# A change to a kernel

A Trainium2 kernel in raw Bass. Each change is traced through the code before it is run; then its result is given, and at the end why.

## The inputs

From the reference program:

~~~python
D_MODEL = 1024
BATCH = 1
SEQ = 128
DEPTH = 2
DEC_BATCH = 1
DEC_SEQ = 512
PAST_LEN = 128
GRID_W = 64
EPS = 1e-6
Q_BLOCK = 128
ROPE_BASE = 10000.0
CHUNK = 128
SG_WIDTH = 512
SG_GROUPS = 8
SG_GROUP_DIM = SG_WIDTH // SG_GROUPS
DIFF_HEADS = 4
DIFF_HEAD_DIM = 64
DIFF_WIDTH = DIFF_HEADS * 2 * DIFF_HEAD_DIM
NA_HEADS = 8
NA_HEAD_DIM = 64
NA_WIDTH = NA_HEADS * NA_HEAD_DIM
NA_WIN_R = 8
NA_WIN_C = 16
FNET_GROUPS = 4
FNET_WIDTH = D_MODEL
FNET_GROUP_DIM = FNET_WIDTH // FNET_GROUPS
N_BRANCH = 4
IN_SIZES = (SG_WIDTH, SG_WIDTH, SG_WIDTH,
            DIFF_WIDTH, DIFF_WIDTH, DIFF_WIDTH, DIFF_WIDTH,
            NA_WIDTH, NA_WIDTH, NA_WIDTH, NA_WIDTH,
            FNET_WIDTH, N_BRANCH * D_MODEL)
IN_WIDTH = sum(IN_SIZES)
IN_SPLITS = tuple(int(v) for v in np.cumsum(IN_SIZES)[:-1])
kernel_name = "hybrid_diffusion_gated_branches_step"
~~~

## The kernel

This version passes the check below. Parts that the changes do not touch are left out, as marked.

~~~python
from contextlib import ExitStack
import concourse.bass as bass
from concourse import mybir
F32 = mybir.dt.float32
F32R = mybir.dt.float32r
ALU = mybir.AluOpType
ACT = mybir.ActivationFunctionType
AX_X = mybir.AxisListType.X
P = 128
D_MODEL = 1024
DEPTH = 2
SEQ = 128
DEC = 512
NTOK = DEC + SEQ
TILES = NTOK // P
KT = D_MODEL // P
# ... lines 17 to 19 left out
SLOT = 1024
# ... lines 21 to 26 left out
FOLDED = NYQ + SEQ
# ... lines 28 to 33 left out
NEG = -1.0e30
WIN = 256
SPAN = WIN + P
SHRINK, CLAMP, OVERFLOW = 2.0 ** -8, 2.0 ** 58, 2.0 ** 112
SIGNALS = {
# ... lines 39 to 87 left out
    ("TP", "diff", True): {"atready": 1, "tpready": 1},
    ("PV", "diff", True): {"pvfree": 1, "pvready": 1},
    ("NR", 0): {"chain": 3},
    ("M", 0): {"dready": 1, "free": 1},
    ("NR", 1): {"chain": 3, "epsd": 1, "powd": 1},
# ... lines 93 to 99 stand in the diff
    ("F", "nq"): {"dready": 1, "free": 1},
    ("F", "nk"): {"dready": 1, "free": 1},
    ("S", "na", True, 0): {"expd": 1, "nmax": 1, "sready": 1},
    ("S", "na", False, 0): {"expd": 1, "nmax": 1, "sadd": 1, "sready": 1},
# ... lines 104 to 139 left out
def interleave(units, fillers):
    out, put, at, places = [], 0, 0, units.count(None)
# ... lines 142 to 155 left out
def differential():
    units = [(f, 0, t) for f in range(4) for t in range(TILES)]
    out, late = [], []
    for u, (f, hh, t) in enumerate(units):
# ... lines 160 to 167 left out
        late = []
        if f and t < 3:
            out.append(("NR", "diff", f - 1, t))
        if f and t == 3:
            late = [("YT", "diff", f - 1)]
    u = len(units) - 1
    out += [("TP", "diff", u, *units[u]), ("PV", "diff", u, *units[u])] + late
# ... lines 175 to 196 stand in the diff
    s = []
    dm = iter([("DM", n) for n in range(DEFERRED)] if l == 0 else [])
    some = lambda n: [d for _, d in zip(range(n), dm)]
# ... lines 200 to 209 left out
    rest = interleave(differential(), parts([("F", "dgate", f) for f in range(4)] + branch(0)))
    before = rest.index(("P", 0, 2))
    for n, step in enumerate(rest):
        s.append(step)
# ... lines 214 to 220 stand in the diff
            between += [("F", n, f + 1) for n in ("nq", "nk", "nv")] + [("VT", f + 1)]
        between += [("F", "ngate", f)]
    s += interleave(neighbourhood(), parts(between + branch(1))) + [("VO", "nv"), ("KO",)]
    s += [("FENCE",), ("LFN",), ("MODG",)]
# ... lines 225 to 237 left out
def plan():
# ... lines 239 to 249 left out
    V = lambda *pj: [("T", "sgv", p, j) for p, j in pj]
# ... lines 251 to 309 left out
class Plan:
    def __init__(self):
        self.seq = plan()
        self.steps = [s for _, s in self.seq]
        self.layer = [l for l, _ in self.seq]
        self.at = {(l, s): i for i, (l, s) in enumerate(self.seq)}
# ... lines 316 to 321 left out
        for i, (l, step) in enumerate(self.seq):
# ... lines 323 to 368 left out
        self.unit = {(s[0], s[1], s[2]): s for s in self.steps if s[0] in ("S", "TP", "PV")}
        self.before, total = [], {}
# ... lines 371 to 378 left out
        step = self.steps[i]
# ... lines 380 to 384 left out
    def signals(self, i):
        out = dict(SIGNALS.get(variant(self.steps[i]), {}))
# ... lines 387 to 400 stand in the diff
class Count:
    def __init__(self):
        self.i, self.mine, self.passed = 0, {}, {}
    def at(self, i):
# ... lines 405 to 408 left out
    def before(self, name):
        return PLAN.before[self.i].get(name, 0)
    def step(self, name, step=None, k=None, layer=None):
        layer = PLAN.layer[self.i] if layer is None else layer
        i = self.i if step is None else PLAN.at[layer, step]
        return PLAN.before[i].get(name, 0) + (PLAN.signals(i).get(name, 0) if k is None else k)
# ... lines 415 to 420 left out
def program(nc, A, O):
    with ExitStack() as ctx:
        def sb(name, shape, dt=F32):
            return ctx.enter_context(nc.sbuf_tensor(name, shape, dt))
# ... lines 425 to 438 left out
        whi = sb("whi", [P, SPLITS, SLOT], F32R)
        wlo = sb("wlo", [P, SPLITS, SLOT], F32R)
        z = sb("z", [P, NTOK])
        gate_m = sb("gate_m", [P, 2, NTOK])
# ... lines 443 to 448 stand in the diff
        amul = sb("amul", [P, KT, 2])
        ggate = sb("ggate", [P, KT, 2])
        bmod = sb("bmod", [P, DEPTH, MODS])
        gpre = sb("gpre", [P, DEPTH, KT])
        gpost = sb("gpost", [P, DEPTH, KT])
# ... lines 454 to 480 left out
        QT, KTt, cK, V, cV = (R1[n] for n in ("QT", "KTt", "cK", "V", "cV"))
        tabs, AB, ABn, Vs = (R1[n] for n in ("tabs", "AB", "ABn", "Vs"))
        stage2, lamv, G, Pm, AT, yb, qr, rt = (R2[n] for n in ("stage2", "lamv", "G", "Pm", "AT", "yb", "qr", "rt"))
        ropeC, ropeS, nko, EO, fgate = (R2[n] for n in ("ropeC", "ropeS", "nko", "EO", "fgate"))
        grow, xres, diag, junk = R1["grow"], R2["xres"], R2["diag"], R2["junk"]
# ... lines 486 to 499 left out
        both = diag[:].rearrange("p k c -> p (k c)")
        less, more = both[:, 0:FOLDED], both[:, 512:512 + FOLDED]
        def tab(name, rows=P):
            return tabs[0:rows, TABS[name]]
        def pos(name):
# ... lines 505 to 512 stand in the diff
            return ps[:, 2 * b:2 * b + 2, 0:HALF]
        def dflat(b, n=NTOK):
# ... lines 515 to 526 left out
        def _(sp):
            for j in range(4):
                sp.dma_start(staged(j), A["w_mod"][:, j, :]).then_inc(sems["wm12"], 16)
            for j in range(TILES):
                sp.dma_start(X[:, j, :], A["x_sample"][j * P:(j + 1) * P, :] if j < 4 else A["x_prompt"]).then_inc(sems[f"xload{j}"], 16)
            count = Count()
            def load_entry(e):
# ... lines 534 to 538 left out
                        sp.wait_ge(sems["dmod"], 2 * (n + 1))
                sp.dma_start(raw[:, e % RAWS, :], A["wstream"][e]).then_inc(sems[f"raw{e % RAWS}"], 16)
            for j in range(4, 4 + len(FIRST)):
# ... lines 542 to 548 stand in the diff
                sp.dma_start(dst, src).then_inc(sems["pro"], 16)
            for e in range(RAWS, len(PLAN.stream)):
                load_entry(e)
# ... lines 552 to 554 left out
        def _(pool):
# ... lines 556 to 601 left out
        def _(act_e):
# ... lines 603 to 615 left out
            if True:
# ... lines 617 to 625 left out
                def load(dst, src, name="load"):
                    act_e.dma_start(dst, src).then_inc(sems[name], 16)
# ... lines 628 to 633 left out
                for i, (layer, step) in enumerate(PLAN.seq):
# ... lines 635 to 648 left out
                            act_e.wait_ge(sems["yout"], count.step("yout", ("Yb", j), layer=layer - 1))
# ... lines 650 to 655 left out
                    elif kind == "H":
# ... lines 657 to 660 left out
                        act_e.wait_ge(sems["chain"], count.step("chain", ("MOD",)))
# ... lines 662 to 664 left out
                        for k in range(4):
                            ins = act_e.activation(h3[:, k, :], ps[:, 5 + 2 * j % 3, k * P:(k + 1) * P], ACT.Identity,
                                                   bias=modv[:, k, c:c + 1], scale=amul[:, k, c:c + 1])
# ... lines 668 to 672 left out
                    elif kind == "HK":
# ... lines 674 to 683 left out
                        act_e.activation(hT[:, 0, k, :], h[:, 0:NTOK], ACT.Copy).then_inc(sems["hhi"], 1)
# ... lines 685 to 689 left out
                    elif kind == "LSG":
                        act_e.wait_ge(sems["htp"], count.before("htp"))
                        if layer:
                            act_e.wait_ge(sems["store"], count.before("store"))
# ... lines 694 to 696 left out
                    elif kind == "LAT":
                        load(cK[:], A["cache_dk"][layer])
                        load(cV[:], A["cache_dv"][layer])
                        load(ropeC[:], A["rope_c"])
                        load(ropeS[:], A["rope_s"])
# ... lines 702 to 708 stand in the diff
                        j = step[1]
                        act_e.wait_ge(sems["tready"], count.step("tready", ("T", "sgv", 3, j)) if layer else
                                      count.step("tready", ("TK", KT - 1), j + 1))
                        squares(ps[:, j, :], junk[:, 0:512], ss[:, 1, j:j + 1])
                    elif kind == "QT":
                        dst, j = (QT, KTt)[step[1] == "dk"], step[2]
# ... lines 715 to 721 left out
                    elif kind == "VO":
                        if step[1] == "nv":
                            act_e.wait_ge(sems[PLAN.free(layer, ("VT", 3))], count.step(PLAN.free(layer, ("VT", 3)), ("VT", 3)))
                        load(O["new_diff_v" if step[1] == "dv" else "new_na_v"][layer], V[:, 4, :], "store")
                    elif kind == "KO":
                        act_e.wait_ge(sems["qtready"], count.step("qtready"))
                        act_e.activation(nko[:], ps[:, 6, :], ACT.Copy).then_inc(sems["kout"], 1)
                        act_e.wait_ge(sems["kout"], count.own("kout"))
                        load(O["new_na_k"][layer], nko[:], "store")
                    elif kind == "F":
                        name, f = step[1], step[2]
                        act_e.wait_ge(sems["dready"], count.step("dready"))
                        if name in ("nq", "nk", "nv"):
                            dst = {"nq": QT, "nk": KTt, "nv": G}[name]
                            scale = 0.125 if name == "nq" else 1.0
                            grid = by_columns(dst[:, f, 0:DEC])
# ... lines 738 to 747 left out
                        elif name != "sgu":
                            if name == "sgg":
                                dst = sgate[:, f % 2, :]
                                if f >= 2:
                                    act_e.wait_ge(sems["zfull"], count.step("zfull", ("SG", f - 2)))
                            elif name == "fgate":
                                dst = fgate[:, f % 2, :]
                                if f >= 2:
                                    act_e.wait_ge(sems["zfull"], count.step("zfull", ("FB", f // 2 - 1)))
                            else:
                                dst = G[:, f, :]
                            act_e.activation(halves(dst), dsplit(b), ACT.Tanh, scale=0.5).then_inc(sems["tanhd"], 1)
# ... lines 760 to 766 left out
                    elif kind == "FB":
# ... lines 768 to 770 left out
                            act_e.wait_ge(sems["chain"], count.step("chain", ("FB", g - 1), 2))
                        act_e.activation(Vs[:], ps[:, 2 * b + 1, 0:FOLDED], ACT.Copy).then_inc(sems["vcopied"], 1)
                        act_e.wait_ge(sems["vcopied"], count.own("vcopied"))
                        for half in range(2):
# ... lines 775 to 783 stand in the diff
                        if name == "diff":
                            n = P if t == 4 else NTOK
                            dst, src = Pm[:, slot, 0:n], scores[:, 0:n]
                        else:
                            n = P if t == 4 else SPAN
                            dst, src = near[:, u % 2, 0:n], ps[:, 4 + u % 2, 0:n]
                            if u >= 4:
                                act_e.wait_ge(sems["stat"], count.step("stat", PLAN.unit["PV", name, u - 4]))
                        if u >= 2:
                            act_e.wait_ge(sems["tpready"], count.step("tpready", PLAN.unit["TP", name, u - 2]))
                        act_e.wait_ge(sems["nmax"], count.step("nmax"))
                        act_e.activation(dst, src, ACT.Exp,
                                         bias=nmax[:, slot:slot + 1], accum_out=esum[:, slot:slot + 1]).then_inc(sems["expd"], 1)
                        act_e.wait_ge(sems["expd"], count.own("expd"))
                    elif kind == "TP":
                        _, name, u, f, hh, t = step
                        n = P if t == 4 else NTOK if name == "diff" else SPAN
                        src = turned[:, 0:n] if name == "diff" else ps[:, 6 + u % 2, 0:n]
# ... lines 802 to 808 stand in the diff
                        act_e.wait_ge(sems["dready"], count.step("dready"))
                        if m >= 2:
                            last = ("P", step[1], m - 2)
# ... lines 812 to 817 left out
                    elif kind == "MX":
                        k = step[1]
                        act_e.wait_ge(sems["mixd"], count.step("mixd", ("P", 3, k)))
# ... lines 821 to 823 left out
                    elif kind == "GR":
                        act_e.wait_ge(sems["dready"], count.step("dready"))
                        act_e.activation(grow[:, step[1], :], dflat(PLAN.buf[i], 1024), ACT.Copy).then_inc(sems[f"free{b}"], 1)
                        act_e.wait_ge(sems[f"free{b}"], count.own(f"free{b}"))
                    elif kind == "LEND":
                        names = ("x_sample", "x_prompt") if layer == 0 else ("y_sample", "y_prompt")
                        if layer:
                            act_e.wait_ge(sems["store"], count.step("store", ("Yb", TILES - 1), layer=layer - 1))
                        of = A if layer == 0 else O
# ... lines 833 to 844 left out
                        act_e.wait_ge(sems["yout"], count.step("yout"))
# ... lines 846 to 849 left out
        def _(dve):
# ... lines 851 to 867 left out
            if True:
# ... lines 869 to 873 left out
                for i, (layer, step) in enumerate(PLAN.seq):
# ... lines 875 to 885 left out
                                          ALU.add).then_inc(sems["chain"], 1)
                        dve.wait_ge(sems["chain"], count.own("chain"))
                        dve.scalar_tensor_tensor(amul[:], modv[:, KT:2 * KT, :], 1.0,
                                                 gpre[:, layer, :].unsqueeze(2).to_broadcast([P, KT, 2]), ALU.add, ALU.mult).then_inc(sems["chain"], 1)
                        dve.wait_ge(sems["chain"], count.own("chain"))
# ... lines 891 to 893 left out
                                          bmod[:, layer, 2 * KT:3 * KT].unsqueeze(2).to_broadcast([P, KT, 2]), ALU.add).then_inc(sems["chain"], 1)
                        dve.wait_ge(sems["chain"], count.own("chain"))
                        dve.tensor_tensor(ggate[:], modv[:, 2 * KT:3 * KT, :],
                                          gpost[:, layer, :].unsqueeze(2).to_broadcast([P, KT, 2]), ALU.mult).then_inc(sems["chain"], 1)
                        dve.wait_ge(sems["chain"], count.own("chain"))
# ... lines 899 to 905 left out
                    elif kind == "DK":
# ... lines 907 to 912 left out
                        if k == 0:
                            dve.wait_ge(sems["modready"], 1)
                            dve.tensor_tensor(modv[:, 0:4, :], ps[:, 5, 0:8].rearrange("p (k c) -> p k c", c=2),
                                              bmod[:, 0, 0:4].unsqueeze(2).to_broadcast([P, 4, 2]), ALU.add).then_inc(sems["modk"], 1)
# ... lines 917 to 920 left out
                            dve.wait_ge(sems["modk"], count.own("modk"))
                        dve.scalar_tensor_tensor(amul[:, k, :], mods[:, 0, 2 * (KT + k):2 * (KT + k) + 2], bmod1[:, k:k + 1],
# ... lines 923 to 929 stand in the diff
                                                         1.0, 0.0, ALU.mult, ALU.add, lam[:, l, 2 + n:3 + n]).then_inc(sems["lamdot"], 1)
                                dve.wait_ge(sems["lamdot"], 2 * l + n + 1)
                        dve.wait_ge(sems["lamexp"], 1)
                        for l in range(DEPTH):
                            dve.tensor_tensor(lam[:, l, 6:7], lam[:, l, 1:2], lam[:, l, 0:1], ALU.subtract).then_inc(sems["chain"], 1)
                            dve.wait_ge(sems["chain"], count.own("chain"))
                            dve.tensor_tensor(lam[:, l, 6:7], lam[:, l, 6:7], lam[:, l, 4:5], ALU.subtract).then_inc(sems["chain"], 1)
                            dve.wait_ge(sems["chain"], count.own("chain"))
                            dve.tensor_scalar(subln[:, l:l + 1], subln[:, l:l + 1], lam[:, l, 5:6], 0.5, ALU.mult, ALU.mult).then_inc(sems["chain"], 1)
                            dve.wait_ge(sems["chain"], count.own("chain"))
# ... lines 940 to 971 left out
                        dve.wait_ge(sems["load"], count.step("load", ("LSG",)))
# ... lines 973 to 985 left out
                            dve.wait_ge(sems["load"], count.step("load", ("LAT",)))
# ... lines 987 to 1007 left out
                                                  ropeC[:, j, :].unsqueeze(1).to_broadcast([P, 8, DH]), ALU.mult).then_inc(sems["chain"], 1)
                                dve.wait_ge(sems["chain"], count.own("chain"))
# ... lines 1010 to 1020 left out
                                        ins.then_inc(sems["chain"], 1)
                                        dve.wait_ge(sems["chain"], count.own("chain"))
                                dve.tensor_tensor(qr[:, j, :], rt[:, 0, :], rt[:, 1, :], ALU.add).then_inc(sems["rope"], 1)
                                dve.wait_ge(sems["rope"], count.own("rope"))
                    elif kind == "F":
                        name, f = step[1], step[2]
                        if name in ("dgate", "ngate", "sgg", "fgate"):
                            dst = {"sgg": sgate[:, f % 2, :], "fgate": fgate[:, f % 2, :]}.get(name, G[:, f % 4, :])
# ... lines 1029 to 1032 left out
                        elif name == "sgu":
# ... lines 1034 to 1036 left out
                            dst = halves(sgate[:, f % 2, :])
                            dve.scalar_tensor_tensor(dst, dsplit(b), 0.5, dst, ALU.mult, ALU.mult).then_inc(sems[f"free{b}"], 1)
# ... lines 1039 to 1044 left out
                    elif kind == "SG":
                        f = step[1]
                        dve.wait_ge(sems["dready"], count.step("dready"))
                        dve.tensor_tensor(z[:].rearrange("p (n t) -> p n t", n=TILES),
                                          dflat(b).rearrange("p (n t) -> p n t", n=TILES),
                                          bsb[:, f, :].unsqueeze(1).to_broadcast([P, TILES, P]), ALU.add).then_inc(sems[f"free{b}"], 1)
                        dve.wait_ge(sems[f"free{b}"], count.own(f"free{b}"))
                        last = ("F", "sgu", f)
                        dve.wait_ge(sems[PLAN.free(layer, last)], count.step(PLAN.free(layer, last), last))
                        dve.tensor_tensor(z[:], z[:], sgate[:, f % 2, :], ALU.mult).then_inc(sems["zfull"], 1)
# ... lines 1055 to 1064 stand in the diff
                        if name == "diff":
# ... lines 1066 to 1075 stand in the diff
                        dve.wait_ge(sems["nmax"], count.own("nmax"))
                        if m == 1:
                            n, slot, r = P if t == 4 else NTOK, 2 * u % 4, u % 4 * 2
                            dve.wait_ge(sems["expd"], count.step("expd"))
                            dve.reciprocal(rsum[:, r:r + 2], esum[:, slot:slot + 2]).then_inc(sems["stat"], 1)
                            dve.wait_ge(sems["stat"], count.own("stat"))
                            if True:
                                dve.scalar_tensor_tensor(comb_c[:, 0:1], rsum[:, r + 1:r + 2], lam[:, layer, 6:7],
                                                         esum[:, slot:slot + 1], ALU.mult, ALU.mult).then_inc(sems["chain"], 1)
                                dve.wait_ge(sems["chain"], count.own("chain"))
# ... lines 1086 to 1088 left out
                    elif kind == "PV":
                        _, name, u, f, hh, t = step
                        r = (u % 4) * 2
                        if f >= 2 and t in (0, 4):
                            dve.wait_ge(sems["dready"], count.step("dready", ("YT", name, f - 2)))
                        if name == "na":
                            dve.wait_ge(sems["expd"], count.step("expd", PLAN.unit["S", name, u]))
                            dve.reciprocal(rsum[:, r:r + 1], esum[:, u % 4:u % 4 + 1]).then_inc(sems["stat"], 1)
                            dve.wait_ge(sems["stat"], count.own("stat"))
                        dve.wait_ge(sems["pvready"], count.step("pvready"))
                        if name == "diff":
                            dve.tensor_scalar(yb[:, f % 2, t, :], out_pv, rsum[:, r:r + 1], None, ALU.mult).then_inc(sems["pvfree"], 1)
                            dve.wait_ge(sems["pvfree"], count.own("pvfree"))
                        else:
                            dve.tensor_scalar(yb[:, f % 2, t, hh * 64:hh * 64 + 64], ps[:, 6 + u % 2, SPAN:SPAN + 64],
                                              rsum[:, r:r + 1], 0.5, ALU.mult, ALU.mult).then_inc(sems["pvfree"], 1)
                            dve.wait_ge(sems["pvfree"], count.own("pvfree"))
# ... lines 1106 to 1110 left out
                            dve.tensor_scalar(z3, y3, SHRINK, CLAMP, ALU.mult, ALU.min).then_inc(sems["chain"], 1)
                            dve.wait_ge(sems["chain"], count.own("chain"))
                            dve.tensor_scalar(z3, z3, -CLAMP, None, ALU.max).then_inc(sems["chain"], 1)
                            dve.wait_ge(sems["chain"], count.own("chain"))
                            dve.tensor_tensor(z[:], z[:], z[:], ALU.mult).then_inc(sems["chain"], 1)
                            dve.wait_ge(sems["chain"], count.own("chain"))
                        elif part == 1:
                            dve.tensor_reduce(ss[:, 0, 0:TILES], z3, AX_X, ALU.add).then_inc(sems["chain"], 1)
                            dve.wait_ge(sems["chain"], count.own("chain"))
                            dve.tensor_scalar(finite[:, 0:TILES], ss[:, 0, 0:TILES], OVERFLOW, None, ALU.is_lt).then_inc(sems["chain"], 1)
                            dve.wait_ge(sems["chain"], count.own("chain"))
                            dve.tensor_scalar(ss[:, 0, 0:TILES], ss[:, 0, 0:TILES], OVERFLOW, 1.0 / (SHRINK * SHRINK * P),
                                              ALU.min, ALU.mult).then_inc(sems["chain"], 1)
                            dve.wait_ge(sems["chain"], count.own("chain"))
# ... lines 1125 to 1128 left out
                            dve.tensor_tensor(rstd[:, 0:TILES], rstd[:, 0:TILES], finite[:, 0:TILES], ALU.mult).then_inc(sems["chain"], 1)
                            dve.wait_ge(sems["chain"], count.own("chain"))
# ... lines 1131 to 1141 left out
                                              ALU.mult).then_inc(sems["chain"], 1)
                            dve.wait_ge(sems["chain"], count.own("chain"))
# ... lines 1144 to 1149 left out
                            dve.wait_ge(sems["load"], count.step("load", ("LFN",)))
# ... lines 1151 to 1153 left out
                                              ALU.add).then_inc(sems["chain"], 1)
# ... lines 1155 to 1180 left out
                    elif kind == "FB":
                        g = step[1]
                        dve.wait_ge(sems["vcopied"], count.step("vcopied"))
                        U, row = ps[:, 2 * b, 0:FOLDED], ps[0:1, 4 + g % 2, 0:FOLDED]
# ... lines 1185 to 1247 left out
        def _(pe):
# ... lines 1249 to 1259 left out
            if True:
# ... lines 1261 to 1265 left out
                for i, (layer, step) in enumerate(PLAN.seq):
# ... lines 1267 to 1279 left out
                    if kind == "H":
                        j = step[1]
                        pe.wait_ge(sems["xn"], count.step("xn", ("Xb", j)))
                        for a in range(2):
# ... lines 1284 to 1286 left out
                            for k in range(4):
                                at = (4 * a + k) * P
# ... lines 1289 to 1315 left out
                    elif kind == "T" and len(step) == 4:
                        _, name, part, j = step
# ... lines 1318 to 1354 left out
                    elif kind in ("F", "M", "P", "PART"):
                        whole = step[1] if kind == "PART" else step
                        small = whole[0] == "P" and whole[1] < 3
                        src, base, at, ks = (act if whole[0] == "P" else hT), 0, 0, KT
                        if small:
                            base, at, ks = 4 * (whole[1] % 2), 4 * (whole[2] % 2), 4
# ... lines 1361 to 1374 left out
                    elif kind == "SG":
                        f = step[1]
                        if f == 0:
                            pe.wait_ge(sems["load"], count.step("load", ("LSG",)))
                            pe.wait_ge(sems["tfree"], count.before("tfree"))
# ... lines 1380 to 1385 left out
                    elif kind == "QT":
# ... lines 1387 to 1391 left out
                        if PLAN.before[i].get("qtfree", 0) >= 2:
                            pe.wait_ge(sems["qtfree"], PLAN.before[i]["qtfree"] - (0 if j == 0 else 1))
# ... lines 1394 to 1396 left out
                    elif kind == "KO":
                        pe.wait_ge(sems["atready"], count.before("atready"))
                        pe.wait_ge(sems["pvfree"], count.before("pvfree"))
                        for f in range(4):
                            ins = pe.transpose(ps[:, 6, f * P:(f + 1) * P], KTt[:, f, DEC:NTOK], ident[:])
# ... lines 1402 to 1411 stand in the diff
                            if name == "diff":
                                pe.wait_ge(sems["load"], count.step("load", ("LAT",)))
                            else:
                                pe.wait_ge(sems["bias"], count.step("bias", ("E", 0)))
                        if name == "na" and t == 4 and hh == 0:
                            for last in (("F", "nq", f), ("F", "nk", f)):
                                pe.wait_ge(sems[PLAN.free(layer, last)], count.step(PLAN.free(layer, last), last))
# ... lines 1419 to 1433 stand in the diff
                            pe.matmul(scores[:, 0:DEC], q, KTt[row:row + 64, f, 0:DEC], start=True, stop=True)
                            ins = pe.matmul(scores[:, DEC:NTOK], q, cK[row:row + 64, f, :], start=True, stop=True)
                        ins.then_inc(sems["sready"], 1)
                    elif kind == "TP":
                        _, name, u, f, hh, t = step
                        slot = (2 * u) % 4 if name == "diff" else u % 2
                        if name == "diff":
                            pe.wait_ge(sems["comb"], count.step("comb", ("S", name, u, f, hh, t, 1)))
                        else:
                            pe.wait_ge(sems["expd"], count.step("expd", ("S", name, u, f, hh, t, 0)))
                        if name == "na" and u >= 2:
# ... lines 1445 to 1452 stand in the diff
                        ins.then_inc(sems["tpready"], 1)
                    elif kind == "PV":
                        _, name, u, f, hh, t = step
                        wide = P if name == "diff" else 64
                        c0 = f * P + hh * 64
                        pe.wait_ge(sems["atready"], count.step("atready", ("TP", name, u, f, hh, t)))
# ... lines 1459 to 1468 stand in the diff
                        f = step[1]
                        last = ("F", "nv", f)
# ... lines 1471 to 1474 left out
                    elif kind == "YT":
                        f = step[2]
                        if step[1] == "diff":
                            pe.wait_ge(sems["nrm"], count.step("nrm", ("NR", "diff", f, 2)))
                        else:
                            pe.wait_ge(sems["pvfree"], count.before("pvfree"))
                        for t in range(TILES):
                            at = t * P + 64 if step[1] == "na" and t < 4 else t * P
# ... lines 1483 to 1532 left out
def constants(np):
# ... lines 1534 to 1559 left out
                       ("alt", alt[None]), ("pick", np.eye(P, GROUPS)), ("sign", sign)):
        tabs[:, TABS[name]] = part
    _, dc, inside = window(np)
# ... lines 1563 to 1569 stand in the diff
    }
def window(np):
    q, k = np.arange(P), np.arange(WIN)
# ... lines 1573 to 1576 left out
    dc, inside = [], []
# ... lines 1578 to 1617 left out
def kernel(**inputs):
# ... lines 1619 to 1636 left out
    wide = x["w_mod"][0, :, 0:512].reshape(KT, P, 512).transpose(1, 0, 2).reshape(P, 4, SLOT)
# ... lines 1638 to 1649 left out
    dr, dc, _ = window(np)
# ... lines 1651 to 1653 left out
    A = {k: nc.dram_tensor(f"in_{k}", arrays[f"in_{k}"].shape, F32, kind="ExternalInput").ap() for k in a}
    outs = {"y_prompt": (SEQ, D_MODEL), "y_sample": (DEC, D_MODEL), "new_diff_k": (DEPTH, SEQ, 512),
            "new_diff_v": (DEPTH, SEQ, 512), "new_na_k": (DEPTH, SEQ, 512), "new_na_v": (DEPTH, SEQ, 512)}
    O = {k: nc.dram_tensor(f"out_{k}", s, F32, kind="ExternalOutput").ap() for k, s in outs.items()}
# ... lines 1658 to 1663 left out
~~~

## The check

Each version is built for the chip and then run in the instruction-level simulator with its race detector on. The run must end, and the outputs must be finite and agree with the reference within bounds. A version can fail by a data race, a semaphore race, a deadlock, NaN or inf, wrong values, a read of memory that it has not written, or a refusal by the build. The simulator fills memory that was never written with NaN and refuses most reads of bytes that still belong to an earlier tile.

## Change 1, to the kernel above

~~~diff
--- before.py
+++ after.py
@@ -93,7 +93,7 @@
     ("NR", 2): {"chain": 1, "nrm": 5},
     ("P", 0): {"dready": 1, "free": 1},
     ("YT", "diff"): {"acthi": 1, "actlo": 1, "dready": 1, "free": 1},
-    ("LNA",): {"load": 48},
+    ("LNA",): {"load": 32},
     ("F", "nv"): {"dready": 1, "free": 1},
     ("VT",): {"dready": 1, "free": 1},
     ("E",): {"bias": 1, "bload": 16},
@@ -175,22 +175,25 @@
     out += [("NR", "diff", 3, p) for p in range(3)]
     return out + [None] * 3 + [("YT", "diff", 3)]
 def neighbourhood():
-    units = [(f, hh, t) for f in range(4) for hh in range(2) for t in [4, 0, 1, 2, 3]]
+    units = [(f, hh, t) for f in range(4) for t in [4, 0, 1, 2, 3] for hh in range(2)]
+    both = lambda kind, u: [(kind, "na", n, *units[n]) for n in (u, u + 1)]
     out, late = [], []
-    for u, (f, hh, t) in enumerate(units):
-        if t == 4 and 2 * f + hh < 7:
-            out.append(("E", 2 * f + hh + 1))
-        out += [("S", "na", u, f, hh, t, 0), None]
+    for u in range(0, len(units), 2):
+        f, _, t = units[u]
+        if t == 4 and f < 3:
+            out += [("E", 2 * f + 2), ("E", 2 * f + 3)]
+        out += [s + (0,) for s in both("S", u)]
         if u:
-            out.append(("TP", "na", u - 1, *units[u - 1]))
-        if u >= 2:
-            out.append(("PV", "na", u - 2, *units[u - 2]))
-        out += late
+            out += both("TP", u - 2)
+        out.append(None)
+        if u:
+            out += both("PV", u - 2)
+        out += late + [None]
         late = []
-        if u >= 2 and units[u - 2][0] != units[u - 1][0]:
-            late = [("YT", "na", units[u - 2][0])]
-    u = len(units) - 1
-    out += [("TP", "na", u, *units[u]), ("PV", "na", u - 1, *units[u - 1]), None, ("PV", "na", u, *units[u])]
+        if u and units[u - 2][0] != f:
+            late = [("YT", "na", f - 1)]
+    u = len(units) - 2
+    out += both("TP", u) + [None] + both("PV", u)
     return out + [None] * 2 + [("YT", "na", 3)]
 def layer_middle(l):
     T = lambda name: [("T", name, p) for p in range(4)]
@@ -214,7 +217,7 @@
         if step[0] == "S" and n < before:
             s += some(1)
     assert not some(1)
-    s += [("FENCE",), ("LNA",), ("E", 0), ("F", "nq", 0), ("F", "nk", 0), ("F", "nv", 0), ("VT", 0)]
+    s += [("FENCE",), ("LNA",), ("E", 0), ("E", 1), ("F", "nq", 0), ("F", "nk", 0), ("F", "nv", 0), ("VT", 0)]
     between = []
     for f in range(4):
         if f < 3:
@@ -387,14 +390,14 @@
         if "free" in out:
             out[f"free{self.buf[i]}"] = out.pop("free")
         if "bload" in out:
-            out[f"bload{self.steps[i][1] % 2}"] = out.pop("bload")
+            out[f"bload{self.steps[i][1] % 4}"] = out.pop("bload")
         return out
 PLAN = Plan()
 SLOTS = PLAN.slots
 SEMS = ["raw0", "raw1", "hi", "lo", "used", "dready", "free0", "free1", "tready", "tfree", "sready", "sadd", "nmax", "expd",
         "stat", "comb", "tpready", "atready", "pvready", "pvfree", "nrm", "epsd", "powd", "xss", "xn", "zfull", "ysum",
         "acthi", "actlo", "fold", "vcopied", "rope", "qtready", "qtfree", "tanhd", "htp", "hfree", "hhi", "hlo", "dmod",
-        "load", "bload0", "bload1", "store", "bias", "kout", "diag", "yout", "chain", "mixd",
+        "load", "bload0", "bload1", "bload2", "bload3", "store", "bias", "kout", "diag", "yout", "chain", "mixd",
         "first", "crow", "pro", "early", "xload0", "xload1", "xload2", "xload3", "xload4", "setup", "tanhc", "silu", "rows",
         "modk", "moddot", "modrow", "modcopied", "modready", "lamdot", "lamexp", "hfreed"] + [f"wm{n}" for n in range(13)]
 UNFENCED = {"raw0", "raw1", "hi", "lo", "used"}
@@ -443,6 +446,7 @@
         ident = sb("ident", [P, P])
         ones = sb("ones", [P, P])
         subln = sb("subln", [P, DEPTH])
+        colmask = sb("colmask", [P, 64])
         mods = sb("mods", [P, DEPTH, 2 * MODS])
         bmod1 = sb("bmod1", [P, KT])
         modv = sb("modv", [P, MODS, 2])
@@ -505,8 +509,9 @@
             return tab(name).rearrange("p (a c) -> p a c", a=2)
         pflat = Pm[:].rearrange("p a c -> p (a c)")
         near = pflat[:, 0:2 * SPAN].rearrange("p (a c) -> p a c", a=2)
-        ebias = pflat[:, 2 * SPAN:2 * SPAN + 1024].rearrange("p (a c) -> p a c", a=2)
-        wmask = pflat[:, 2 * SPAN + 1024:2 * SPAN + 1536]
+        spill = AT[:].rearrange("p a c -> p (a c)")[:, 768:1280]
+        ebias = [pflat[:, 2 * SPAN + 512 * n:2 * SPAN + 512 * n + 512] for n in range(3)] + [spill]
+        turned_sb = AT[:].rearrange("p a c -> p (a c)")[:, 0:768].rearrange("p (a c) -> p a c", a=2)
         ps = ctx.enter_context(nc.psum_tensor("ps", [P, 8, 512], F32))
         sems = {n: ctx.enter_context(nc.semaphore(n)) for n in SEMS}
         def dsplit(b):
@@ -542,7 +547,7 @@
                 sp.dma_start(staged(j), A["w_mod"][:, j, :]).then_inc(sems[f"wm{j - 4}"], 16)
                 if j in (4, 6):
                     load_entry(j // 2 - 2)
-            for dst, src in ((gpost[:], A["g_post"]),
+            for dst, src in ((gpost[:], A["g_post"]), (colmask[:], A["colmask"]),
                              (subln[:], A["diff_subln_g"]),
                              (lamv[:], A["lam_vecs"].partition_broadcast(P)),
                              (lam[:, :, 4:6], A["lam_init"].partition_broadcast(P))):
@@ -702,7 +707,6 @@
                     elif kind == "LNA":
                         load(cK[:], A["cache_nk"][layer])
                         load(cV[:], A["cache_nv"][layer])
-                        load(wmask, A["colmask"])
                     elif kind == "LFN":
                         load(tabs[:], A["dft"])
                     elif kind == "VS":
@@ -775,9 +779,9 @@
                             act_e.wait_ge(sems["zfull"], count.step("zfull", k=half + 1))
                             operand_hi(2 * g + half, z[:], act)
                     elif kind == "E":
-                        if step[1]:
+                        if step[1] >= 4:
                             act_e.wait_ge(sems["sadd"], count.before("sadd"))
-                        load(ebias[:, step[1] % 2, :], A["rpb"][layer, step[1]], f"bload{step[1] % 2}")
+                        load(ebias[step[1] % 4], A["rpb"][layer, step[1]], f"bload{step[1] % 4}")
                     elif kind == "S":
                         _, name, u, f, hh, t, m = step
                         slot = (2 * u + m) % 4 if name == "diff" else u % 4
@@ -802,7 +806,8 @@
                         if u >= 2:
                             act_e.wait_ge(sems["pvready"], count.step("pvready", PLAN.unit["PV", name, u - 2]))
                         act_e.wait_ge(sems["tpready"], count.step("tpready"))
-                        act_e.activation(AT[:, u % 2, 0:n], src, ACT.Copy).then_inc(sems["atready"], 1)
+                        dst = AT[:, u % 2, 0:n] if name == "diff" else turned_sb[:, u % 2, 0:n]
+                        act_e.activation(dst, src, ACT.Copy).then_inc(sems["atready"], 1)
                         act_e.wait_ge(sems["atready"], count.own("atready"))
                     elif kind == "M":
                         m = step[2]
@@ -923,7 +928,7 @@
                                                  gpre[:, 0, k:k + 1].to_broadcast([P, 2]), ALU.add, ALU.mult).then_inc(sems["modk"], 1)
                         dve.wait_ge(sems["modk"], count.own("modk"))
                     elif kind == "LAM":
-                        dve.wait_ge(sems["pro"], 16 * 4)
+                        dve.wait_ge(sems["pro"], 16 * 5)
                         for l in range(DEPTH):
                             for n in range(2):
                                 dve.tensor_tensor_reduce(lamv[:, l, 2 * n, :], lamv[:, l, 2 * n, :], lamv[:, l, 2 * n + 1, :],
@@ -1055,10 +1060,11 @@
                         dve.wait_ge(sems["zfull"], count.own("zfull"))
                         operand_lo(f, z[:], act)
                     elif kind == "E":
-                        if step[1] == 0:
-                            dve.wait_ge(sems["load"], count.step("load", ("LNA",)))
-                        dve.wait_ge(sems[f"bload{step[1] % 2}"], count.step(f"bload{step[1] % 2}"))
-                        dve.tensor_tensor(ebias[:, step[1] % 2, :], ebias[:, step[1] % 2, :], wmask, ALU.add).then_inc(sems["bias"], 1)
+                        name = f"bload{step[1] % 4}"
+                        dve.wait_ge(sems[name], count.step(name))
+                        grid = ebias[step[1] % 4].rearrange("p (c r a) -> p c r a", c=8, a=8)
+                        dve.tensor_tensor(grid, grid, colmask[:].rearrange("p (c a) -> p c a", c=8).unsqueeze(2).to_broadcast([P, 8, 8, 8]),
+                                          ALU.add).then_inc(sems["bias"], 1)
                         dve.wait_ge(sems["bias"], count.own("bias"))
                     elif kind == "S":
                         _, name, u, f, hh, t, m = step
@@ -1066,10 +1072,10 @@
                             slot, src = (2 * u + m) % 4, scores[:, 0:P if t == 4 else NTOK]
                         else:
                             slot, src = u % 4, ps[:, 4 + u % 2, 0:P if t == 4 else SPAN]
-                        dve.wait_ge(sems["sready"], count.step("sready"))
+                        dve.wait_ge(sems["sready"], count.step("sready", PLAN.unit["S", name, u | 1] if name == "na" else None))
                         if name == "na" and t < 4:
                             o = WIN * (t == 3)
-                            dve.tensor_tensor(src[:, 0:WIN], src[:, 0:WIN], ebias[:, hh, o:o + WIN],
+                            dve.tensor_tensor(src[:, 0:WIN], src[:, 0:WIN], ebias[(2 * f + hh) % 4][:, o:o + WIN],
                                               ALU.add).then_inc(sems["sadd"], 1)
                             dve.wait_ge(sems["sadd"], count.own("sadd"))
                         dve.tensor_reduce(nmax[:, slot:slot + 1], src, AX_X, ALU.max, negate=True).then_inc(sems["nmax"], 1)
@@ -1402,10 +1408,9 @@
                         ins.then_inc(sems["qtready"], 1)
                     elif kind == "S":
                         _, name, u, f, hh, t, m = step
-                        if name == "na" and u >= 2:
-                            pe.wait_ge(sems["expd"], count.step("expd", PLAN.unit["S", name, u - 2]))
-                        else:
-                            pe.wait_ge(sems["expd"], count.before("expd"))
+                        if name == "na" and hh:
+                            continue
+                        pe.wait_ge(sems["expd"], count.before("expd"))
                         if u == 0:
                             pe.wait_ge(sems["tfree"], count.before("tfree"))
                             pe.wait_ge(sems["qtfree"], count.before("qtfree"))
@@ -1419,15 +1424,22 @@
                         row = 64 * (m if name == "diff" else hh)
                         q = QT[row:row + 64, f, t * P:(t + 1) * P]
                         if name == "na":
-                            out = ps[:, 4 + u % 2, :]
-                            keys = KTt[row:row + 64, f, min(t, 2) * P:min(t, 2) * P + WIN]
-                            if t == 3:
-                                keys = KTt[row:row + 64, f, 0:DEC].rearrange("p (b c) -> p b c", b=4)[:, 0:4:3]
-                            if t == 4:
-                                ins = pe.matmul(out[:, 0:P], q, KTt[row:row + 64, f, DEC:NTOK], start=True, stop=True)
-                            else:
-                                pe.matmul(out[:, 0:WIN], q, keys, start=True, stop=True)
-                                ins = pe.matmul(out[:, WIN:SPAN], q, cK[row:row + 64, f, :], start=True, stop=True)
+                            operands = []
+                            for h in range(2):
+                                half = slice(64 * h, 64 * h + 64)
+                                q = QT[half, f, t * P:(t + 1) * P]
+                                keys = KTt[half, f, min(t, 2) * P:min(t, 2) * P + WIN]
+                                if t == 3:
+                                    keys = KTt[half, f, 0:DEC].rearrange("p (b c) -> p b c", b=4)[:, 0:4:3]
+                                operands.append((ps[:, 4 + h, :], q, keys, cK[half, f, :], KTt[half, f, DEC:NTOK]))
+                            if t < 4:
+                                for out, q, keys, _, _ in operands:
+                                    pe.matmul(out[:, 0:WIN], q, keys, start=True, stop=True)
+                            for out, q, _, cached, own in operands:
+                                at = 0 if t == 4 else WIN
+                                ins = pe.matmul(out[:, at:at + P], q, own if t == 4 else cached, start=True, stop=True)
+                                ins.then_inc(sems["sready"], 1)
+                            continue
                         elif t == 4:
                             ins = pe.matmul(scores[:, 0:P], q, KTt[row:row + 64, f, DEC:NTOK], start=True, stop=True)
                         else:
@@ -1445,8 +1457,9 @@
                             pe.wait_ge(sems["atready"], count.step("atready", PLAN.unit["TP", name, u - 2]))
                             pe.wait_ge(sems["pvfree"], count.step("pvfree", PLAN.unit["PV", name, u - 2]))
                         elif count.before("pvfree"):
-                            pe.wait_ge(sems["atready"], count.before("atready"))
-                            pe.wait_ge(sems["pvfree"], count.before("pvfree"))
+                            of = step if name == "diff" else PLAN.unit["TP", name, 0]
+                            pe.wait_ge(sems["atready"], count.step("atready", of, 0))
+                            pe.wait_ge(sems["pvfree"], count.step("pvfree", of, 0))
                         dst, src = (turned, Pm[:, slot, :]) if name == "diff" else (ps[:, 6 + u % 2, :], near[:, u % 2, :])
                         for c in range(1 if t == 4 else 5 if name == "diff" else 3):
                             ins = pe.transpose(dst[:, c * P:(c + 1) * P], src[:, c * P:(c + 1) * P], ident[:])
@@ -1459,10 +1472,11 @@
                         if name == "na" and t == 4 and hh == 0:
                             pe.wait_ge(sems[PLAN.free(layer, ("VT", f))], count.step(PLAN.free(layer, ("VT", f)), ("VT", f)))
                         out = out_pv if name == "diff" else ps[:, 6 + u % 2, SPAN:SPAN + 64]
+                        stat = AT[:, u % 2, :] if name == "diff" else turned_sb[:, u % 2, :]
                         of = range(4) if name == "diff" else (0, 3) if t == 3 else (t, t + 1)
                         tiles = [V[:, 4, c0:c0 + wide]] if t == 4 else [V[:, c, c0:c0 + wide] for c in of] + [cV[:, c0:c0 + wide]]
                         for c, v in enumerate(tiles):
-                            ins = pe.matmul(out[:, 0:wide], AT[:, u % 2, c * P:(c + 1) * P], v, start=c == 0,
+                            ins = pe.matmul(out[:, 0:wide], stat[:, c * P:(c + 1) * P], v, start=c == 0,
                                             stop=c == len(tiles) - 1)
                         ins.then_inc(sems["pvready"], 1)
                     elif kind == "VT":
@@ -1563,7 +1577,7 @@
     lam_init = np.array([0.8 - 0.6 * math.exp(-0.3 * n) for n in range(DEPTH)])
     return {
         "ident": np.eye(P, dtype=np.float32),
-        "colmask": np.where(inside, 0.0, NEG).astype(np.float32),
+        "colmask": np.where(inside.reshape(P, 8, 8, 8)[:, :, 0], 0.0, NEG).reshape(P, 64).astype(np.float32),
         "rope_c": tiles(cos), "rope_s": tiles(sin),
         "dft": tabs.astype(np.float32),
         "lam_init": np.stack([lam_init, 1 - lam_init], 1)[None].astype(np.float32),
~~~

### Trace

1. The hunks, in order.
- `("LNA",)` load count goes 48 to 32.
- `neighbourhood()`: units become (f, t, hh). S, TP and PV come in pairs, and E comes two at a time for f<3.
- `("E", 1)` is added before the first S.
- `bload` goes modulo 4, with semaphores `bload2` and `bload3`.
- New SBUF tile `colmask` [P, 64].
- `ebias` gets four slots, three in `pflat` and `spill` = AT flat 768:1280. `turned_sb` = AT flat 0:768. `wmask` is removed.
- `colmask` is loaded on `pro`.
- LNA loses its third load.
- ACT E waits on `sadd` only for step ≥ 4.
- ACT TP for na writes `turned_sb`.
- LAM waits for `pro` at 80.
- DVE E loses the `load` wait and adds a broadcast `colmask`.
- DVE S waits on `sready` of unit `u | 1` and reads `ebias[(2f+hh)%4]`.
- PE S issues both heads at hh=0, into banks 4 and 5.
- The PE TP fallback waits are pinned to na unit 0.
- PE PV reads `turned_sb`.
- The host mask shrinks to 64 columns.

2. Counts. LNA issues two loads, `cK` and `cV`, so 2×16 = 32. The `pro` list has five DMAs, so 80 matches `16 * 5`. Each PE S pair increments `sready` twice, once per `operands` entry, and the signal table counts 1 for each of the two steps. At u=0, DVE waits for before+2, which both increments meet. All three totals agree.

3. Slot ranges. SPAN = 384, so `near` is pflat 0:768 and the `ebias` slots are 768:1280, 1280:1792 and 1792:2304. `Pm` has four slots of at least NTOK = 640 columns (`Pm[:, slot, 0:n]`, slot modulo 4), which gives 2560 or more, so 2304 fits. `AT` has two rows of at least 640, which gives 1280 or more. `turned_sb` rows are 0:384 and 384:768, and `spill` is 768:1280, so they are disjoint and in bounds.

4. Bias slot reuse. Does a load overwrite a bias still being read? At f=0, E2 and E3 fill slots 2 and 3 for the first time in the phase, after `("FENCE",)`. At f=1, u=10, E4 and E5 refill slots 0 and 1, last read by heads 0 and 1 at u=2..9. `act_e.wait_ge(sems["sadd"], count.before("sadd"))` covers those eight reads. At f=2, E6 and E7 follow u=12..19 under the same wait. On the read side, E and S both run on DVE, and E ends with `dve.wait_ge(sems["bias"], count.own("bias"))`. Each `bload` slot has one DMA in flight at a time. No overwrite is open here.

5. `colmask`. It is written once on `pro` and read by DVE in E. The LAM wait for 80 runs on DVE, and its `lam[:, layer, 6:7]` feeds the diff S steps, which come before the na phase. The view has three free dims (8, 8, 8) with both inputs starting at partition 0. Whether the mask is constant along the dropped axis depends on `window`, whose lines are left out.

6. Score banks. The PE pair for u waits `count.before("expd")`, which covers the exps of u−2 and u−1 that read banks 4 and 5. DVE's reduces precede those exps through `nmax`. The two heads use partitions 0:64 and 64:128, so they are different row tiles. The Trainium skill, "PSUM — Partial Sum Buffer", warns that different row tiles must not write one bank at the same time. Here h=0 goes to bank 4 and h=1 to bank 5. DVE reads neither bank until both `sready` increments have landed.

7. `near` and banks 6, 7. The plan order per pair is S(u), S(u+1), TP(u−2), TP(u−1), PV(u−2), PV(u−1). ACT's exp(u) waits on `tpready` of TP(u−2), which PE issues after the S(u) matmuls and which waits on `expd`(u−2), `atready`(u−4) and `pvfree`(u−4). ACT handled TP(u−4) a pair earlier. DVE handled PV(u−4) before S(u). The next PE pair waits for exp(u) and exp(u+1) only after TP(u−2) and TP(u−1) are issued, so there is no cycle. The ACT write of `turned_sb[u%2]` waits on `pvready`(u−2), the last reader of that row. For TP(1), the pinned wait stops at the counts before TP(0), which suffices because bank 7 is not the bank TP(0) writes. YT(f−1) at u=10 follows PV(8) and PV(9), and `count.before("pvfree")` covers all ten units.

8. The waits that go with the removed block. DVE E loses `dve.wait_ge(sems["load"], count.step("load", ("LNA",)))` at step 0. That wait sat on the same semaphore as `load(cK[:], A["cache_nk"][layer])` and `load(cV[:], A["cache_nv"][layer])`. Did anything else depend on it? For na, PE S at u=0 has only `pe.wait_ge(sems["bias"], count.step("bias", ("E", 0)))`, while the direct `load` wait in that block is on `("LAT",)` and for diff alone. The old chain was: LNA loads complete, DVE E0 passes its wait, `bias` increments, PE reads `cK` and `cV`. After the change, E0's `bias` depends only on `bload0`, the `rpb` load.

9. Following it. The first `cK` read is `cached` = `cK[half, f, :]` at u=2 (f=0, t=0) in layer 0, and the first `cV` read is PV(2). The printed waits ahead of them are `expd`, `tfree`, `qtfree`, `bias`, the F frees, `atready`, `pvfree` and the VT free. ACT's printed waits on `load` are none, since LNA issues its DMAs and moves on. DVE's printed `load` waits name LSG, LAT and LFN, and PE's name LSG and LAT.

10. Could `bload0` stand in, since E0's DMA leaves the ACT queue after the `cK` and `cV` loads? The Trainium skill, "DMA: Bandwidth & Descriptors", states that completion is not FIFO per issuing engine and that the ordering a kernel author has is the DMA's completion semaphore. The `cK` and `cV` writes signal `load`, and no wait on that count precedes the matmul. The DMA write of `cK` and the PE read at u=2 have no semaphore path between them. The FENCE step precedes LNA in the plan, so it does not cover these loads.

11. Weighing. Counts, ranges, bank use and the pair schedule close on printed lines, and no deadlock shows in the na loop. The one fault is the lost `load` wait, which leaves `cK` and `cV` unordered against their PE readers in both layers, on every schedule. The first meeting is the `cached` matmul of na unit 2 in layer 0. Wrong values from stale diff cache data would need a slow DMA and rank below it, as does the mask layout of step 5. The forecast is a reported data race on `cK`.

Verdict before the run: it fails with a data race (chance of passing: 14 in 100).

### Result

The version passed the check. It also gave the right result on a Trainium2 chip.

## Why change 1 passed

A near version deadlocked:

~~~text
DeadlockException: Deadlock detected!
simulate(): machine quiescent with 7 timeline(s) still parked — deadlock:
  Core 0: ACT waits for PE, PE waits for ACT.
  Core 0: ACT is stuck at I-2300 (EventSemaphore, just before kernel.py:799): tpready (Sem116) is 21 and must be >= 22. PE I-11411 (Matmult, kernel.py:1464) would add 1, but comes 1 instruction after I-11410, where PE is stuck; 98 more instructions would add to it.
  Core 0: PE is stuck at I-11410 (EventSemaphore, just before kernel.py:1464): atready (Sem117) is 20 and must be >= 21. ACT I-2304 (Activation, kernel.py:810) would add 1, but comes 3 instructions after I-2300, where ACT is stuck; 99 more instructions would add to it.
[cut]
~~~

From that version to this one:

~~~diff
--- before.py
+++ after.py
@@ -1458,6 +1458,7 @@
                             pe.wait_ge(sems["pvfree"], count.step("pvfree", PLAN.unit["PV", name, u - 2]))
                         elif count.before("pvfree"):
-                            pe.wait_ge(sems["atready"], count.before("atready"))
-                            pe.wait_ge(sems["pvfree"], count.before("pvfree"))
+                            of = step if name == "diff" else PLAN.unit["TP", name, 0]
+                            pe.wait_ge(sems["atready"], count.step("atready", of, 0))
+                            pe.wait_ge(sems["pvfree"], count.step("pvfree", of, 0))
                         dst, src = (turned, Pm[:, slot, :]) if name == "diff" else (ps[:, 6 + u % 2, :], near[:, u % 2, :])
                         for c in range(1 if t == 4 else 5 if name == "diff" else 3):
~~~

The tightest place is PE's `TP` step for na unit 1. The plan now runs S(2), S(3), TP(0), TP(1), and ACT's exp for unit 3 waits on `tpready` of TP(1): 20 diff units + 2 = 22. Unit 1 takes the `elif count.before("pvfree")` branch. In the near version `count.before("atready")` counts TP(0)'s copy too, 20 + 1 = 21, and ACT issues that copy only after exp(3). That is the message: ACT parked at I-2300 with `tpready` 21 of 22, PE at I-11410 with `atready` 20 of 21. `of = ... PLAN.unit["TP", name, 0]` with k = 0 holds the wait at 20. This suffices, since TP(1) writes bank 7 while TP(0)'s copy reads bank 6. The rule comes from the code.

The dropped `load` wait is likely covered by `bload0`. The Trainium skill, "DMA: Bandwidth & Descriptors", states that each DMA engine consumes a ring in order and that its semaphore increment lands only after its earlier writes. E0's load follows the `cK` and `cV` loads on ACT's queue and fills 128 partitions, so likely on all 16 engines (the `rpb` shape is not printed). `bload0`, then `bias`, then PE's wait at u = 0 then orders them. Which edge the detector used is not shown, and the lines left out may hold another wait on `load`.

The trace in hindsight. Step 10 went wrong. It asked whether `bload0` could stand in and answered that "completion is not FIFO per issuing engine", taking half of the page it cited. The page's counter-example is a later one-engine DMA after a sixteen-engine one; the same passage says the increment is a strongly ordered write behind that engine's earlier writes. The step assumed the warning applied without counting engines. E0's slot `ebias[0]` is `pflat[:, ...]`, all 128 partitions, for which the page gives 16 engines when the source's slowest dim, not printed here, is also a multiple of 16, and `load` issues all three DMAs from `act_e`. So step 10's "no semaphore path between them" and step 11's "on every schedule" do not follow. Step 7 closed the pinned wait correctly on banks, but did not notice that the pin is what breaks the cycle between exp(3) and TP(1). Step 7 also misplaced YT: `late` is set at the end of the pass for u=10 and emitted in the pass for u=12, after PV(10) and PV(11), so `count.before("pvfree")` covers twelve na units, the ten that YT needs among them. The counts in steps 2 to 4 recount correctly.

To carry over. When a wait on a DMA's semaphore is removed, check whether the reader still waits on a later DMA from the same queue and how many engines each uses before calling a race. When steps are regrouped into pairs, recount every `count.before` wait for the second member of the first pair against the other engine's program order.
